# A change to a kernel

A Trainium2 kernel in raw Bass. Each change is traced through the code before it is run; then its result is given, and at the end why.

## The inputs

From the reference program:

~~~python
D_MODEL = 2048
BATCH = 1
SEQ = 256
DEPTH = 1
BRANCH_WIDTH = 1024
N_BRANCH = 3
GLA_HEADS = 4
GLA_DK = 128
GLA_DV = 256
GLA_RANK = 16
GLA_TAU = 16.0
GLA_CHUNK = 64
SWA_Q_HEADS = 16
SWA_KV_HEADS = 2
SWA_HEAD_DIM = 64
SWA_WINDOW = 128
MOBA_HEADS = 8
MOBA_HEAD_DIM = 128
MOBA_BLOCK = 256
MOBA_TOPK = 3
MOBA_Q_CHUNK = 16
DEEPNORM_ALPHA = (2 * DEPTH) ** 0.25
DEEPNORM_BETA = (8 * DEPTH) ** -0.25
LN_EPS = 1e-5
RMS_EPS = 1e-6
IN_SPLITS = (
    GLA_HEADS * GLA_DK, GLA_HEADS * GLA_DK, GLA_HEADS * GLA_DV, GLA_RANK, BRANCH_WIDTH,
    SWA_Q_HEADS * SWA_HEAD_DIM, SWA_KV_HEADS * SWA_HEAD_DIM, SWA_KV_HEADS * SWA_HEAD_DIM, BRANCH_WIDTH,
    MOBA_HEADS * MOBA_HEAD_DIM, MOBA_HEADS * MOBA_HEAD_DIM, MOBA_HEADS * MOBA_HEAD_DIM, BRANCH_WIDTH,
    N_BRANCH * D_MODEL,
)
VALUE_SEGMENTS = (2, 7, 11)
D_IN = sum(IN_SPLITS)
_first_inputs = first_inputs
_narrow_inputs = first_inputs
MIX_WIDTH = D_MODEL
CONV_CH = MIX_WIDTH // 2
CONV_GROUPS = 8
CHUNK = 64
def setup_inputs(seed=0):
    out = dict(first_inputs(seed))
    for name, value in second_inputs(seed + 1).items():
        if name != "x":
            out[name + "_2"] = value
    for name, value in third_inputs(seed + 2).items():
        if name != "x":
            out[name + "_3"] = value
    return out
def setup_inputs(seed=0):
    import zlib
    import numpy as np
    out = dict(_drawn_inputs(seed))
    spreads = {}
    factors = {'swa_sinks': 3.647, 'b_i_3': 6.288}
    for name, (base, spread) in spreads.items():
        noise = np.random.default_rng([zlib.crc32(name.encode()), seed]).standard_normal(out[name].shape)
        drawn = base * np.exp(spread * noise) if base else spread * noise
        out[name] = __import__('jax').numpy.asarray(drawn.astype(out[name].dtype))
    for name, factor in factors.items():
        out[name] = (out[name] * factor).astype(out[name].dtype)
    return out
~~~

## The kernel

This version passes the check below. Parts that the changes do not touch are left out, as marked.

~~~python
import math
from contextlib import ExitStack, contextmanager
import concourse.bass as bass
from concourse import mybir
import numpy as np
F32 = mybir.dt.float32
F32R = mybir.dt.float32r
I32 = mybir.dt.int32
ALU = mybir.AluOpType
ACT = mybir.ActivationFunctionType
AX = mybir.AxisListType.X
ds = bass.ds
P = 128
S = 256
D = 2048
KT = D // P
CH = 2
TW = 512
RING = 4
AHEAD = RING - 1
# ... lines 21 to 35 left out
CONV_W, SHORT_W, GD_H = 31, 4, 8
# ... lines 37 to 58 left out
R_CM = R_GLAG + 1
T_GDNW = 2
R_ALL = 64
# ... lines 62 to 67 stand in the diff
    BA, BA_OUT, GATES, CUM = 0, 8, 10, 14
    SHORT, BUILD, INVERSE, VALUES, OUT, CONV = 48, (92, 108), (118, 130), (124, 138), 142, 150
    def head(h):
        return Slots.BUILD[h // 4] + 2 * (h % 4)
class Count:
    def __init__(self):
        self.n, self.i, self.per = {}, None, {}
    def now(self, sem, k=0):
        v = self.n.get(sem, 0)
        self.n[sem] = v + k
        return v if self.i is None else v + self.i * self.per[sem]
    def next(self, sem, k=1):
        self.now(sem, k)
        return self.now(sem)
# ... lines 82 to 91 left out
class Section:
    def __init__(self, n, chunks, first, tiles, u0):
        self.n, self.chunks, self.first, self.tiles, self.u0 = n, chunks, first, tuple(tiles), u0
    def more(self, it):
        return it * (2 * self.chunks // RING)
    def chunk(self, u, c):
        return self.first + (u ^ self.u0) * self.chunks + c
# ... lines 99 to 101 left out
def plan_weights():
    first = [("aqk", 2), ("av", 2), ("bq", 2), ("bkv", 1), ("cqk", 4), ("cv", 2), ("ag", 2), ("bg", 2),
# ... lines 104 to 109 left out
    tiles, plan, widths, landed, u0 = [0, 0], {}, [], [], 0
    for name, n in order:
        chunks = {"down2": D_FF2 // P // CH, "down3": D_FF3 // P // CH}.get(name, KT // CH)
        plan[name] = Section(n, chunks, len(widths), tiles, u0)
        total = n * (chunks + BW // P // CH) if name == "merge" else n * chunks
        for c in range(total):
            widths.append(WIDTHS.get(name, TW))
            before = landed[-RING] if len(landed) >= RING else 0
# ... lines 118 to 125 left out
def tiles_of(eng, sec, unroll=False, opens=False, closes=False):
    n, a, b = sec.n, sec.u0, 1 - sec.u0
    pairs = n // 2 - closes
    alone = pairs if unroll else min(1, pairs) if opens else 0
    if pairs - alone == 1:
        alone = pairs
    for i in range(alone):
        yield 2 * i, a, i
        yield 2 * i + 1, b, i
    if alone < pairs:
        with eng.Fori(alone, pairs) as i:
            yield 2 * i, a, i
            yield 2 * i + 1, b, i
    if closes:
        yield 2 * pairs, a, pairs
        yield 2 * pairs + 1, b, pairs
    if n % 2:
        yield n - 1, a, pairs
def build(nc, I, out):
    plan, widths, landed = plan_weights()
    ctx = ExitStack()
    with ctx:
# ... lines 148 to 156 left out
        w_hi = sb("w_hi", [P, RING, CH, TW], F32R)
        w_lo = sb("w_lo", [P, RING, CH, TW], F32R)
        xT_at = free[0]
        x_both = sb("x_both", [P, KT, 2, S], F32R)
        x_hi, x_lo = x_both[:, :, 0], x_both[:, :, 1]
        xT = sb("xT", [P, 2 * KT, S], at=xT_at)
        xtok_at = free[0]
        xtok = sb("xtok", [P, 2, D])
        xtok_r = sb("xtok_r", [P, 2, D], F32R, xtok_at)
        ln_at = free[0]
        ln_gb = sb("ln_gb", [P, 2, D])
# ... lines 168 to 193 left out
        ps = ctx.enter_context(nc.psum_tensor("ps", [P, 8, 512], F32))
# ... lines 195 to 205 left out
        eps_ln, eps_rms, one, eps_diff = cols(0, 1), cols(1, 1), cols(2, 1), cols(3, 1)
# ... lines 207 to 211 left out
        stat = cols(72, 64)
        nmax, rsum, rinv, esink = ([cols(at + k, 4) for at in (136, 432)] for k in (0, 4, 8, 12))
        tokc = cols(160, 128)
# ... lines 215 to 218 left out
        w_used = [sem(f"w_used{s}") for s in range(RING)]
# ... lines 220 to 225 left out
        par_landed, ln_landed = sem("par_landed"), sem("ln_landed")
        out_written = sem("out_written")
        iotas, ident_ready = sem("iotas"), sem("ident_ready")
        dve_order, act_order = sem("dve_order"), sem("act_order")
        table_ready, tableT_ready, table_zeroed = sem("table_ready"), sem("tableT_ready"), sem("table_zeroed")
        xTp_ready, xTp_used = sem("xTp_ready"), sem("xTp_used")
        x_cols = sem("x_cols")
        half_done = sem("half_done")
        var_ready, std_ready, rstd_ready = sem("var_ready"), sem("std_ready"), sem("rstd_ready")
# ... lines 235 to 393 left out
        def _(sp):
# ... lines 395 to 397 left out
            def load(g, more, pieces):
                if g >= RING:
                    sp.wait_ge(lo_ready[g % RING], g // RING + more)
# ... lines 401 to 415 left out
            def parameters(c):
                if c == RING:
                    sp.wait_ge(table_zeroed, 1)
                if c < RING:
                    return
                for dst, src in params[5 * (c - RING):5 * (c - RING) + 5]:
                    sp.dma_start(dst, src).then_inc(par_landed, 16)
# ... lines 423 to 437 left out
            for j in range(4):
                for b in range(3):
                    gate_at, branch_at = C_MG + b * D + j * TW, j * TW
                    for c in range(MERGE):
                        g, more = sec.first + b * MERGE + c, j * (3 * MERGE // RING)
# ... lines 443 to 446 left out
                        if b == 0 and c == 2:
                            sp.wait_ge(tile_free[sec.u0], sec.tiles[sec.u0] + 3 * j)
# ... lines 449 to 451 left out
            tile_loads("wo", I["w_o"], 0)
            w = I["w_in_2"]
            sp.dma_start(ba_w, w[:, C_BA2:C_BA2 + 16].rearrange("(k p) c -> p k c", p=P)).then_inc(ba_landed, 16)
# ... lines 455 to 458 left out
            tile_loads("wout2", I["w_out_2"], 0, order=MIXED2)
            tile_loads("gu", I["w_gate_up_2"], 0, second=D_FF2)
            tile_loads("down2", I["w_down_2"], 0)
# ... lines 462 to 471 left out
            tile_loads("va", w, C_VA, 384)
            tile_loads("om", w, C_OM, 384)
# ... lines 474 to 484 stand in the diff
        posy = area(2048 + 3 * P, P)
        @block.gpsimd
# ... lines 487 to 494 left out
        def _(pe):
            n = Count()
            def products(out, left, right, start, stop):
                first = pe.matmul(out, left[0], right[0], start=start, stop=False)
                pe.matmul(out, left[0], right[1], start=False, stop=False)
# ... lines 500 to 506 stand in the diff
                    if opens is not None:
                        normed, base = opens
                        if not normed and c in (2, 4):
                            transpose_x(range(c + 2, c + 4), normed)
                        pe.wait_ge(xTp_used, base + c + 1)
                    chunk(g + c, more)
                    x = src(c, s)
                    if kind == "wide":
                        for k in range(CH):
                            for e in range(width // P):
                                first = pe.matmul(ps[:, at + e, :], w_hi[:, s, k, e * P:(e + 1) * P],
                                                  x_both[:, c * CH + k].rearrange("p h s -> p (h s)"), start=(c == 0 and k == 0), stop=False)
                                if k == 0 and e == 0:
                                    first.then_inc(w_used[(g + c - 1) % RING], 1)
                        if turning:
                            transpose_x(range(c + 1, c + 3), True)
                        for k in range(CH):
                            for e in range(width // P):
                                last = pe.matmul(ps[:, at + e, 0:S], w_lo[:, s, k, e * P:(e + 1) * P], x_hi[:, c * CH + k, :],
                                                 start=False, stop=(c == chunks - 1 and k == CH - 1))
# ... lines 527 to 545 stand in the diff
                        for e in range(width // P if kind == "F" else 2):
                            go, end = c == 0 and k == 0, c == chunks - 1 and k == CH - 1
                            if kind == "F":
                                out, go = ps[:, 2 * u + e // 2, (e % 2) * S:(e % 2) * S + S], go and e % 2 == 0
                                end = end and (e % 2 == 1 or e == width // P - 1)
                                wv = [v[:, s, k, e * P:(e + 1) * P] for v in (w_hi, w_lo)]
                                first, last = products(out, wv, [v[:, k, :] for v in x], go, end)
                            else:
                                out = ps[:, 2 * u + e, 0:width]
                                wv = [v[:, s, k, 0:width] for v in (w_hi, w_lo)]
                                first, last = products(out, [v[:, k, e * P:(e + 1) * P] for v in x], wv, go, end)
                            if k == 0 and e == 0 and g + c > 0:
                                first.then_inc(w_used[(g + c - 1) % RING], 1)
                        if c == chunks - 1 and k == CH - 1:
                            last.then_inc(tile_done[u], 1)
                        if side is not None and (halves or k == CH - 1):
# ... lines 562 to 573 stand in the diff
            def project_opening(name, normed=True, side=None, kind="F"):
                sec, base = plan[name], n.now(xTp_used)
                if normed:
                    pe.wait_ge(tile_free[sec.u0], sec.tiles[sec.u0])
                    keep_clock(sec.u0, 8)
                    transpose_x(range(2), normed)
                    keep_clock(sec.u0, 2)
                else:
                    transpose_x(range(4), normed)
                for t, u, it in tiles_of(pe, sec, side is not None, opens=True):
                    first = isinstance(t, int) and t == 0
# ... lines 585 to 587 left out
            def in_parts(parts):
                n.now(y_part, 4)
                def src(c, s):
                    pe.wait_ge(y_part, parts[c])
                    at = MIXED2[c] * CH
                    return [v[:, at:at + CH, :] for v in (y_hi, y_lo)]
                return src
            def project_pieces(name, ops, side=None):
# ... lines 596 to 600 left out
                for c in range(sec.chunks):
                    g = sec.first + c
                    chunk(g, 0)
                    for k in range(CH):
                        x = [v[:, c * CH + k, :] for v in (x_hi, x_lo)]
                        banks = set()
                        for kind, col, m, bank, at in ops:
                            w = [v[:, g % RING, k, col:col + m] for v in (w_hi, w_lo)]
                            for e in range(1 if kind == "F" else 2):
                                go = c == 0 and k == 0 and bank not in banks
                                end = c == sec.chunks - 1 and k == CH - 1 and (kind, col, e) == closes[bank]
                                if kind == "F":
                                    first, last = products(ps[0:m, bank, at:at + S], w, x, go, end)
                                else:
                                    first, last = products(ps[:, bank, at + e * m:at + e * m + m],
                                                           [v[:, e * P:(e + 1) * P] for v in x], w, go, end)
                                if not banks and k == 0 and g > 0:
                                    first.then_inc(w_used[(g - 1) % RING], 1)
                                banks.add(bank)
                    if c == sec.chunks - 1:
                        last.then_inc(tile_done[u], 1)
                    if side is not None and c % 2:
# ... lines 623 to 630 stand in the diff
                    for k in range(2):
                        for t in range(2):
                            last = pe.transpose(ps[:, 4 + g % 4, k * S + t * P:k * S + (t + 1) * P].bitcast(F32R),
                                                xtok_r[:, t, (2 * g + k) * P:(2 * g + k + 1) * P], ident_r[:])
                    last.then_inc(xTp_ready, 1)
            def attention_steps(seq):
                at = {k: n.now(k) for k in (logits_used, o_used, probs_ready, probsT_out)}
# ... lines 638 to 688 left out
            def inputs_of(A):
                if A.kind == "swa":
                    pe.wait_ge(root_ready, n.next(root_ready, 2))
# ... lines 692 to 769 left out
            def spread_scales(k, src, heads, at):
                pe.wait_ge(sq3_ready, k + 1)
                pe.wait_ge(o_used, n.now(o_used))
# ... lines 773 to 786 left out
            def first_mixers():
# ... lines 788 to 840 left out
                pe.wait_ge(sq_ready, n.next(sq_ready))
# ... lines 842 to 1018 left out
            hidden = lambda c, s: (h_hi[:, s], h_lo[:, s])
# ... lines 1020 to 1022 left out
            pe.wait_ge(xTp_used, n.now(xTp_used))
# ... lines 1024 to 1051 left out
            for j in range(4):
                for b in range(3):
                    it, g, more = 3 * j + b, sec.first + b * MERGE, j * (3 * MERGE // RING)
                    pe.wait_ge(tile_free[gate], sec.tiles[gate] + it)
                    tile("T", gate, g, more, sec.chunks, stationary(x_hi, x_lo), TW)
# ... lines 1057 to 1060 left out
                    tile("T", branch, g + sec.chunks, more, MERGE - sec.chunks, stationary(y1_hi, y1_lo, 8 * b), TW)
            def merged(c, s):
                if c == 2 and n.now(m_turned, 1) == 0:
# ... lines 1064 to 1079 stand in the diff
            project("vm", "T", width=384, side=side)
            project("qkc", "F", side=side)
            project("vc", "T", side=side)
            project("qka", "F", side=side)
            project("va", "T", width=384, side=side)
            project("om", "F", width=384, side=side)
            def mixed(c, s):
# ... lines 1087 to 1096 stand in the diff
            def link(ins):
                ins.then_inc(act_order, 1)
                act.wait_ge(act_order, n.next(act_order))
            for c in range(4):
                act.dma_start(xtok[:, :, c * TW:(c + 1) * TW], I["x"].rearrange("(t p) c -> p t c", p=P)[:, :, c * TW:(c + 1) * TW])\
                   .then_inc(x_landed[c], 16)
            def split(g, more=0, rows=None):
                s, width = g % RING, TW
                if isinstance(more, int):
                    g, more = g + more * RING, 0
                    if g >= len(widths):
                        return
                    width = widths[g]
                act.wait_ge(w_landed[s], landed[g] + more * 16)
                if g >= RING:
                    act.wait_ge(w_used[s], g // RING + more)
                last = act.activation(w_hi[:, s, :, 0:width], ring[:, s, :, 0:width], ACT.Copy)
# ... lines 1114 to 1132 stand in the diff
                def before(c):
                    if t is None:
                        if 0 < c < 3:
                            take_x(range(2 * c + 2, 2 * c + 4))
                    elif c in (0, 1):
                        take_x(range(2 * c, 2 * c + 2))
                    elif c in (3, 5):
# ... lines 1140 to 1143 left out
            def prime_hidden(name):
                for c in range(AHEAD):
                    s = (plan[name].first + c) % RING
                    act.activation(h_hi[:, s], hid[:, c * CH:(c + 1) * CH, :], ACT.Copy).then_inc(h_primed_hi, 1)
            def take_x(groups):
                for g in groups:
                    act.wait_ge(xTp_ready, n.next(xTp_ready))
                    act.activation(x_hi[:, 2 * g:2 * g + 2, :], ps[:, 4 + g % 4, :].rearrange("p (a s) -> p a s", a=2), ACT.Copy)\
                       .then_inc(xh_ready, 1)
            def load_ln(g, b):
                act.dma_start(ln_gb[:, 0, :], g.to_broadcast([P, D])).then_inc(ln_landed, 16)
                act.dma_start(ln_gb[:, 1, :], b.to_broadcast([P, D])).then_inc(ln_landed, 16)
# ... lines 1156 to 1164 left out
            def exp_steps(seq):
# ... lines 1166 to 1170 left out
                for s in range(4 * len(seq) + (8 if late else 6)):
                    g, u = (s - 2) // 4, (s - 2) % 4
                    if u < 2 and 0 <= g < len(seq):
# ... lines 1174 to 1178 left out
                        for t, (c0, c1) in enumerate(((0, P), (P, 384))):
# ... lines 1180 to 1184 left out
                            sums = {} if A.kind == "mlstm" else {"accum_out": rsum[e][:, k:k + 1]}
                            last = act.activation(A.p[:, u, c0:c1], A.sm[:, u, c0:c1], ACT.Exp,
                                                  bias=nmax[e][:, k:k + 1], **sums)
# ... lines 1188 to 1197 left out
            def third_mixers():
# ... lines 1199 to 1204 left out
                act.activation(t_ef, t_ef, ACT.Ln, bias=one).then_inc(log_ready, 1)
# ... lines 1206 to 1216 left out
                act.wait_ge(o_used, n.next(o_used, len(first_pairs) + mls.pairs))
# ... lines 1218 to 1259 left out
            def first_mixers():
# ... lines 1261 to 1264 left out
                act.activation(a_e[:, 0], a_e[:, 0], ACT.Ln, bias=one).then_inc(gla_act, 1)
# ... lines 1266 to 1294 left out
            def roots(dst, heads, scale, eps):
                for g in range(heads // 2):
                    act.wait_ge(ss_ready, n.next(ss_ready))
# ... lines 1298 to 1306 stand in the diff
                    take_x(range(2 * g, 2 * g + 2))
            def at_start(t):
                taken = opening(None)
                def before(c):
                    if t == 0:
                        taken(c)
                    elif c == 6:
# ... lines 1314 to 1339 left out
            for j in range(4):
                for b in range(3):
                    g, more = sec.first + b * MERGE + AHEAD, j * (3 * MERGE // RING)
                    for c in range(sec.chunks):
                        if c + AHEAD == sec.chunks - 1:
                            new = g - AHEAD + sec.chunks
                            act.wait_ge(lo_ready[new % RING], new // RING + more)
# ... lines 1347 to 1354 left out
                    for c in range(sec.chunks, MERGE):
                        split(g + c, more)
            def before_wo(c):
                if c == 2:
                    take_merged(3)
                if c == 4:
                    act.wait_ge(stage_over, 1)
# ... lines 1362 to 1369 stand in the diff
                sec = plan[name]
                for t, u, it in tiles_of(act, sec, opens=True, closes=True):
                    if isinstance(t, int) and t == sec.n - 2:
                        act.wait_ge(tile_free[1 - sec.u0], sec.tiles[1 - sec.u0] + 2)
                        prime_hidden("down2")
                    splits(sec, u, it, before=opening(t))
# ... lines 1376 to 1395 left out
            def second_mixers():
                for at in range(1000):
                    if at == 12:
# ... lines 1399 to 1401 left out
                        act.activation(t_e, t_e, ACT.Ln, bias=one).then_inc(gate_act, 1)
# ... lines 1403 to 1408 left out
                    for f in range(2):
                        if at == (90, 106)[f]:
                            act.wait_ge(sums2_ready, 3 + f)
                            act.activation(t_ln[:, f].rearrange("p w t c -> p (w t c)"), ps[:, 7, 16 * f:16 * f + 16], ACT.Ln,
                                           bias=eps_rms).then_inc(ln2_ready, 1)
# ... lines 1414 to 1442 left out
            def output_step(at):
# ... lines 1444 to 1454 left out
                if at == 9:
                    for half in range(2):
                        act.wait_ge(vn_mm, 5 + half)
                        r = d_osq[:, 4 * half:4 * half + 4].rearrange("p a s -> p (a s)")
                        act.activation(r, flat(4 + 2 * half), ACT.Ln, bias=eps_rms, scale=1.0 / (P * P)).then_inc(os_act, 1)
# ... lines 1460 to 1504 left out
            sec = plan["wout2"]
            def norm_rows(c):
                if c == 6:
                    act.wait_ge(stage_over, 2)
# ... lines 1509 to 1523 stand in the diff
                act.wait_ge(kif_landed, 32)
                act.activation(kif_hi[:], kif_w, ACT.Copy).then_inc(kif_hi_ready, 1)
            side = third_mixers()
            for t, u, it in tiles_of(act, plan["qkm"], True):
                splits(plan["qkm"], u, it, before=opening(t, third_rows), side=side if t else None)
            pass_by("qi", "vm", "qkc", "vc", "qka", "va", unroll=True, side=side)
            sec = plan["om"]
            for t, u, it in tiles_of(act, sec, True):
                splits(sec, u, it, side=side)
                act.wait_ge(tile_done[u], sec.taken(t)[1])
                act.activation(e_gate[:, 3 * t:3 * t + 3, :].rearrange("p a s -> p (a s)"),
                               ps[:, 2 * u:2 * u + 2, :].rearrange("p a s -> p (a s)")[:, 0:3 * S],
                               ACT.Sigmoid).then_inc(tile_free[u], 1)
# ... lines 1537 to 1544 stand in the diff
                    act.wait_ge(hid_ready, 2)
                    prime_hidden("down3")
                splits(sec, u, it, before=opening(t))
# ... lines 1548 to 1552 left out
                act.wait_ge(relu_done, t + 1)
                act.activation(hid[:, ds(4 * t, 4), :].rearrange("p a s -> p (a s)"), v, ACT.Square)\
                   .then_inc(hid_ready, 1)
# ... lines 1556 to 1563 stand in the diff
            def link(ins):
                ins.then_inc(dve_order, 1)
                dve.wait_ge(dve_order, n.next(dve_order))
# ... lines 1567 to 1570 left out
            def stt(o, a, s, b, op0, op1, **kw):
                return dve.scalar_tensor_tensor(o, a, s, b, op0, op1, **kw)
# ... lines 1573 to 1613 left out
            def split(g, more=0, rows=None):
                s, width = g % RING, TW
                if isinstance(more, int):
                    g, more = g + more * RING, 0
                    if g >= len(widths):
                        return
                    width = widths[g]
                dve.wait_ge(hi_ready[s], g // RING + 1 + more)
                last = tt(w_lo[:, s, :, 0:width], ring[:, s, :, 0:width], w_hi[:, s, :, 0:width].bitcast(F32), ALU.subtract)
                if rows is not None:
                    last = tt(h_lo[:, s], hid[:, rows:rows + CH, :], h_hi[:, s].bitcast(F32), ALU.subtract)
                last.then_inc(lo_ready[s], 1)
            def splits(sec, u, it, hidden=False, before=None, side=None, every=1, halves=False, final=False):
                for c in range(AHEAD, AHEAD + sec.chunks):
                    if before is not None:
# ... lines 1629 to 1635 stand in the diff
            def pass_by(*names, side=None, every=1):
                for name in names:
                    for t, u, it in tiles_of(dve, plan[name]):
                        splits(plan[name], u, it, side=side, every=every)
            def opening(t, name):
                def before(c):
# ... lines 1642 to 1651 left out
            def prime_hidden(name, times):
                for c in range(AHEAD):
                    s = (plan[name].first + c) % RING
                    dve.wait_ge(h_primed_hi, AHEAD * times + c + 1)
                    tt(h_lo[:, s], hid[:, c * CH:(c + 1) * CH, :], h_hi[:, s].bitcast(F32), ALU.subtract)\
                        .then_inc(h_primed, 1)
            def take_x(groups):
                for g in groups:
                    dve.wait_ge(xh_ready, n.next(xh_ready))
                    lo, hi = (v[:, 2 * g:2 * g + 2, :] for v in (x_lo, x_hi))
                    tt(lo, ps[:, 4 + g % 4, :].rearrange("p (a s) -> p a s", a=2), hi.bitcast(F32), ALU.subtract).then_inc(xTp_used, 1)
            def split_y(y, a, b):
                link(dve.tensor_copy(y_hi[:, a:b], y[:, a:b]))
                tt(y_lo[:, a:b], y[:, a:b], y_hi[:, a:b].bitcast(F32), ALU.subtract).then_inc(y_part, 1)
                dve.wait_ge(y_part, n.next(y_part))
# ... lines 1667 to 1685 left out
            def attention_steps(seq, scale, mask, y):
# ... lines 1687 to 1700 left out
                def lowered(g, u):
# ... lines 1702 to 1708 left out
                    else:
# ... lines 1710 to 1721 left out
                        stt(sm, ps[:, 4 + u, 0:384], scale(A), added, ALU.mult, ALU.add).then_inc(logits_used, 1)
# ... lines 1723 to 1732 left out
                def weights(g, u):
# ... lines 1734 to 1736 left out
                    if A.kind == "diff":
# ... lines 1738 to 1743 left out
                        stt(p0[:, P:384], p1[:, P:384], r[:, 3:4], p0[:, P:384], ALU.mult, ALU.add).then_inc(probs_ready, 1)
# ... lines 1745 to 1770 left out
                    if u < 2 and 0 <= g < len(seq) and (u == 1 or seq[g][0].outs == 2):
                        weights(g, u)
                    yield
# ... lines 1774 to 1797 stand in the diff
                    if t < sec.n - 1:
                        dve.wait_ge(tile_done[u], sec.tiles[u] + it + 1)
                        stt(xv, xv, ALPHA, ps[:, 2 * u:2 * u + 2, :], ALU.mult, ALU.add).then_inc(tile_free[u], 1)
                        dve.wait_ge(tile_free[u], sec.tiles[u] + it + 1)
                        dve.bn_stats(stat[:, 32 + 6 * t:38 + 6 * t], xv[:, 0])
                        dve.bn_stats(tokc[:, 6 * t:6 * t + 6], xv[:, 1])
# ... lines 1804 to 1824 stand in the diff
                for k in range(SHORT_W):
                    last = dve.tensor_copy(mcw[:, k, :].rearrange("p (a t) -> p a t", a=2),
                                           colp[:, 0:6, R_CM + 2 * k:R_CM + 2 * k + 2].rearrange("p t a -> p a t"))
# ... lines 1828 to 1847 left out
                stt(t_ef, t_lf, -1.0, t_lf, ALU.mult, ALU.min).then_inc(pre_ready, 1)
# ... lines 1849 to 1851 left out
                dve.tensor_reduce(lam[:, 0:2], lam_prod, AX, ALU.add).then_inc(lam_sum, 1)
# ... lines 1853 to 1902 left out
                dve.reciprocal(t_root[:, 0:12], t_root[:, 0:12]).then_inc(scale_ready, 1)
# ... lines 1904 to 1961 left out
            def lo_part3(k, a, b):
                dve.wait_ge(y3_hi, k)
                tt(y_lo[:, a:b], y3[:, a:b], y_hi[:, a:b].bitcast(F32), ALU.subtract).then_inc(y_part, 1)
            def first_mixers():
                yield
                dve.wait_ge(gla_mm, 1)
                for h in range(G_H):
                    tsc(a_b[:, h], ps[:, 4 + h // 2, (h % 2) * S:(h % 2 + 1) * S], colp[:, h, R_GLAB:R_GLAB + 1], ALU.add)\
                        .then_inc(dve_order, 1)
                dve.wait_ge(dve_order, n.next(dve_order, G_H))
                yield
                stt(a_e[:, 0], a_b, -1.0, a_b, ALU.mult, ALU.min).then_inc(gla_vec, 1)
# ... lines 1974 to 1992 left out
                def level_factors(lv):
                    half = 1 << lv
                    before, after = sides(a_b, lv)
# ... lines 1996 to 1998 left out
                    tt(right, after, mid, ALU.subtract).then_inc(gla_vec, 1)
# ... lines 2000 to 2053 left out
                dve.wait_ge(root_ready, n.next(root_ready, 2))
# ... lines 2055 to 2079 left out
            def at_start(t):
                def before(c):
# ... lines 2082 to 2156 left out
            def before_wo(c):
# ... lines 2158 to 2165 left out
            def hidden_up(name):
                sec = plan[name]
                for t, u, it in tiles_of(dve, sec, opens=True, closes=True):
# ... lines 2169 to 2171 left out
                    halves = whole(u ^ sec.u0, t + 1)
                    if u == sec.u0:
                        halves.then_inc(tile_free[u], 1)
                    else:
                        halves.then_inc(up_whole, 1)
# ... lines 2177 to 2179 left out
            def second_mixers():
                wide = wide_conv()
# ... lines 2182 to 2219 left out
            def wide_conv():
                for f in range(2):
                    for p in range(2):
                        before = n.now(wide_order, 2 * CONV_W)
                        for k in range(CONV_W):
                            for e in range(2):
# ... lines 2226 to 2229 left out
                                else:
                                    dve.wait_ge(wide_order, before + 2 * (k - 1) + e + 1)
# ... lines 2232 to 2234 left out
                        dve.wait_ge(wide_order, before + 2 * CONV_W)
            def narrow_step(at):
                if at == 0:
                    dve.wait_ge(ba_hi_ready, 1)
                    tt(ba_lo[:], ba_w, ba_hi[:].bitcast(F32), ALU.subtract).then_inc(ba_ready, 1)
# ... lines 2240 to 2242 left out
                if at == Slots.GATES:
# ... lines 2244 to 2246 left out
                    stt(t_e, t_ba, -1.0, t_ba, ALU.mult, ALU.min).then_inc(gate_pre, 1)
                if at == Slots.CUM:
# ... lines 2249 to 2251 left out
                    stt(t_g, t_x, -1.0, t_A.unsqueeze(1).to_broadcast([P, 2, 8]), ALU.mult, ALU.mult).then_inc(g_ready, 1)
# ... lines 2253 to 2268 left out
            def head_gates(f):
# ... lines 2270 to 2276 left out
                stt(t_gl[:, :, r], t_ln[:, f, 1], -0.5, t_lb[:, :, r], ALU.mult, ALU.add).then_inc(keys_ready, 1)
                dve.wait_ge(keys_ready, f + 1)
            def decays(h):
# ... lines 2280 to 2283 left out
                stt(dt[:, :, S:384], x[:, :, P:S], t_gk[:, 1, h:h + 1], causalT[:, S:384].unsqueeze(1).to_broadcast([P, 2, P]),
                    ALU.subtract, ALU.add).then_inc(dt_ready, 1)
# ... lines 2286 to 2331 left out
            def output_step(at):
# ... lines 2333 to 2335 left out
                if at == 2:
                    dve.wait_ge(vn_mm, 2)
                    dve.wait_ge(vb_ready, 2)
                    tt(d_vb[:, 1], d_vb[:, 1], flat(6), ALU.subtract).then_inc(vb_cut, 1)
# ... lines 2340 to 2347 left out
                if at == 10:
                    dve.wait_ge(os_act, 4)
                    stt(rows(8, 12), rows(8, 12), t_gw, root(0), ALU.mult, ALU.mult).then_inc(y2_done, 1)
# ... lines 2351 to 2362 left out
            def low_part(a, b, count):
                dve.wait_ge(y2_hi, count)
                tt(y_lo[:, a:b], y2[:, a:b], y_hi[:, a:b].bitcast(F32), ALU.subtract).then_inc(y_part, 1)
            def conv_norm_step(at):
                if at == 3:
                    dve.wait_ge(norm_mm, 1)
                    stt(c_acc, ps[:, 4:5, 0:S].to_broadcast([P, 8, S]), -1.0 / 1024, c_acc, ALU.mult, ALU.add).then_inc(norm_vec, 1)
# ... lines 2370 to 2416 left out
            for t, u, it in tiles_of(dve, sec, True):
                splits(sec, u, it, side=side)
# ... lines 2419 to 2422 left out
            layer_norm("wout3")
            for t, u, it in tiles_of(dve, plan["up3"], opens=True, closes=True):
                if isinstance(t, int) and t == plan["up3"].n - 2:
# ... lines 2426 to 2434 stand in the diff
    "gdn_dt_bias_2", "gdn_norm_w_2", "w_out_2", "ln1_g_2", "ln1_b_2", "w_gate_up_2", "w_down_2", "ln2_g_2",
    "ln2_b_2", "w_in_3", "conv_m_3", "b_i_3", "b_f_3", "m_norm_g_3", "lam_q1_3", "lam_k1_3", "lam_q2_3", "lam_k2_3",
# ... lines 2437 to 2457 left out
~~~

## The check

Each version is built for the chip and then run in the instruction-level simulator with its race detector on. The run must end, and the outputs must be finite and agree with the reference within bounds. A version can fail by a data race, a semaphore race, a deadlock, NaN or inf, wrong values, a read of memory that it has not written, or a refusal by the build. The simulator fills memory that was never written with NaN and refuses most reads of bytes that still belong to an earlier tile. The race detector takes semaphore waits and drains, with what follows from them, as order. Queue order serves between TensorE's matmuls and transposes, except in the row-tile case below; on another engine it does not order a compute instruction's write after an earlier compute instruction's read, whatever the distance. It also counts as data races, when nothing orders them, two engines on one PSUM bank and 32-partition quadrant, reads included; two matmuls from different row tiles of one tiling mode into one bank and quadrant; and two Pool instructions in which different Q7 cores both read or both write the same 16 partitions, the cores being counted from each operand's start partition. A wait on an engine's compute instruction covers its earlier compute instructions. Most reads of SBUF or PSUM bytes last written under another tensor's name are refused, padding included.

## Change 1, to the kernel above

~~~diff
--- before.py
+++ after.py
@@ -62,6 +62,7 @@
 MERGE = KT // CH + BW // P // CH
 WIDTHS = {"bkv": 2 * P, "va": 384, "vm": 384, "om": 384}
 W_KIF = 64 + 8 + 12
+LATE, LAST = 3, 4
 MIXED = (0, 1, 2, 6, 7, 3, 4, 5)
 MIXED2 = (4, 5, 0, 1, 2, 3, 6, 7)
 class Slots:
@@ -474,11 +475,12 @@
             tile_loads("wout3", I["w_out_3"], 0, order=MIXED)
             tile_loads("up3", I["w_up_3"], 0)
             tile_loads("down3", I["w_down_3"], 0)
-            for c in range(4):
-                sp.wait_ge(x_cols, 4 * 5 + c + 2)
-                sp.dma_start(out.rearrange("(t p) c -> p t c", p=P)[:, :, c * TW:(c + 1) * TW],
-                             xtok[:, :, c * TW:(c + 1) * TW]).then_inc(out_written, 16)
-            sp.wait_ge(out_written, 4 * 16)
+            for e in range(2):
+                for c in range(4):
+                    sp.wait_ge(x_cols, 4 * 10 + 4 * e + c + 1)
+                    sp.dma_start(out[e * P:(e + 1) * P, c * TW:(c + 1) * TW], xtok[:, e, c * TW:(c + 1) * TW])\
+                      .then_inc(out_written, 16)
+            sp.wait_ge(out_written, 8 * 16)
         posi = area(2048, P)
         posj = area(2048 + P, P)
         posx = area(2048 + 2 * P, P)
@@ -500,7 +502,7 @@
                 return first, pe.matmul(out, left[1], right[0], start=False, stop=stop)
             def chunk(g, more):
                 pe.wait_ge(lo_ready[g % RING], g // RING + 1 + more)
-            def tile(kind, u, g, more, chunks, src, width, opens=None, side=None, halves=False, at=0, normed_next=False):
+            def tile(kind, u, g, more, chunks, src, width, opens=None, side=None, halves=False, at=0, normed_next=0):
                 for c in range(chunks):
                     s = (g + c) % RING
                     turning = opens is not None and opens[0] and c in (1, 3, 5)
@@ -527,19 +529,21 @@
                         if c == chunks - 1:
                             last.then_inc(tile_done[u], 1)
                         continue
-                    if normed_next and c == chunks - 1:
+                    if c == chunks - normed_next:
+                        first_half = [(c, s, x)]
+                        for b in range(c + 1, chunks):
+                            chunk(g + b, more)
+                            first_half.append((b, (g + b) % RING, src(b, (g + b) % RING)))
                         for e in range(2):
-                            for k in range(CH):
-                                wv = [v[:, s, k, 0:width] for v in (w_hi, w_lo)]
-                                first, end = products(ps[:, 2 * u + e, 0:width], [v[:, k, e * P:(e + 1) * P] for v in x], wv,
-                                                      False, k == CH - 1)
-                                if k == 0 and e == 0:
-                                    first.then_inc(w_used[(g + c - 1) % RING], 1)
+                            for b, s, x in first_half:
+                                for k in range(CH):
+                                    wv = [v[:, s, k, 0:width] for v in (w_hi, w_lo)]
+                                    first, end = products(ps[:, 2 * u + e, 0:width], [v[:, k, e * P:(e + 1) * P] for v in x], wv,
+                                                          False, b == chunks - 1 and k == CH - 1)
+                                    if k == 0 and (b > c) == e:
+                                        first.then_inc(w_used[(g + b - 1) % RING], 1)
                             end.then_inc((half_done, tile_done[u])[e], 1)
-                        if side is not None:
-                            next(side)
-                            next(side)
-                        continue
+                        return
                     for k in range(CH):
                         if turning and k == 1:
                             transpose_x(range(c + 1, c + 3), True)
@@ -562,12 +566,12 @@
                             next(side)
             def stationary(hi, lo, at=0):
                 return lambda c, s: [v[:, at + c * CH:at + (c + 1) * CH, :] for v in (hi, lo)]
-            def project(name, kind, src=stationary(x_hi, x_lo), width=TW, side=None, unroll=False, halves=False, norm=False):
+            def project(name, kind, src=stationary(x_hi, x_lo), width=TW, side=None, unroll=False, halves=False, norm=0):
                 sec = plan[name]
-                for t, u, it in tiles_of(pe, sec, unroll or norm or side is not None):
+                for t, u, it in tiles_of(pe, sec, unroll or norm > 0 or side is not None):
                     pe.wait_ge(tile_free[u], sec.tiles[u] + it)
                     tile(kind, u, sec.chunk(u, 0), sec.more(it), sec.chunks, src, width, side=side, halves=halves,
-                         normed_next=norm and t == sec.n - 1)
+                         normed_next=norm if t == sec.n - 1 else 0)
             def keep_clock(u, times):
                 for i in range(times):
                     pe.matmul(ps[:, 2 * u, 0:S], ident, upper[:, 0:S], start=True, stop=True)
@@ -623,8 +627,12 @@
                         next(side)
             def transpose_x(groups, normed):
                 for g in groups:
-                    if normed and (g % 2 == 0 or g == 1):
-                        pe.wait_ge(x_cols, n.next(x_cols))
+                    if normed and g < 2:
+                        pe.wait_ge(x_cols, n.now(x_cols) + 3 + g)
+                    elif normed and g % 2 == 0:
+                        pe.wait_ge(x_cols, n.now(x_cols) + 2 + g)
+                        if g == 6:
+                            n.now(x_cols, 10)
                     elif g % 2 == 0 and not normed:
                         pe.wait_ge(x_landed[g // 2], 16)
                     pe.wait_ge(xTp_used, max(0, n.now(xTp_used, 1) - 3))
@@ -1064,16 +1072,16 @@
                     turn_merged(3)
                 pe.wait_ge(m_split, c // 2 + 1)
                 return stationary(m_hi, m_lo)(c, s)
-            project("wo", "T", merged, norm=True)
+            project("wo", "T", merged, norm=LATE)
             project_opening("cvg0")
             side = second_mixers()
             project("cvg1", "F", side=side, halves=True)
             project("qkv", "F", side=side, halves=True)
             project("z", "F", side=side, halves=True)
-            project("wout2", "T", in_parts((1, 1, 2, 2, 3, 3, 4, 4)), side=side, halves=True, norm=True)
+            project("wout2", "T", in_parts((1, 1, 2, 2, 3, 3, 4, 4)), side=side, halves=True, norm=LATE)
             project_opening("gu", kind="wide")
             pe.wait_ge(h_primed, AHEAD)
-            project("down2", "T", hidden, norm=True)
+            project("down2", "T", hidden, norm=LATE)
             side = third_mixers()
             project_opening("qkm", side=side)
             project("qi", "F", side=side)
@@ -1087,10 +1095,10 @@
                 pe.wait_ge(y_part, n.now(y_part) + (2, 3, 5, 5, 5, 5, 6, 6)[c])
                 at = MIXED[c] * CH
                 return [v[:, at:at + CH, :] for v in (y_hi, y_lo)]
-            project("wout3", "T", mixed, norm=True)
+            project("wout3", "T", mixed, norm=LATE)
             project_opening("up3", kind="wide")
             pe.wait_ge(h_primed, 2 * AHEAD)
-            project("down3", "T", hidden, norm=True)
+            project("down3", "T", hidden, norm=LAST)
         @block.scalar
         def _(act):
             n = Count()
@@ -1114,19 +1122,22 @@
                 if rows is not None:
                     last = act.activation(h_hi[:, s], hid[:, rows:rows + CH, :], ACT.Copy)
                 last.then_inc(hi_ready[s], 1)
-            def splits(sec, u, it, hidden=False, before=None, side=None, every=1, halves=False, final=False):
+            def splits(sec, u, it, hidden=False, before=None, side=None, every=1, halves=False, final=False, normed=False):
                 for c in range(AHEAD, AHEAD + sec.chunks):
                     if before is not None:
                         before(c - AHEAD)
+                    if normed and c == AHEAD + sec.chunks - 2:
+                        ln_root(0)
                     split(sec.chunk(u, c), sec.more(it), c % sec.chunks * CH if hidden and not (final and c >= sec.chunks) else None)
                     if side is not None and (c - AHEAD) % every == every - 1:
                         next(side)
                         if halves:
                             next(side)
-            def pass_by(*names, hidden=False, unroll=False, side=None, every=1):
+            def pass_by(*names, hidden=False, unroll=False, side=None, every=1, norm=False):
                 for name in names:
                     for t, u, it in tiles_of(act, plan[name], unroll):
-                        splits(plan[name], u, it, hidden, side=side, every=every, final=hidden and t == plan[name].n - 1)
+                        last = norm and t == plan[name].n - 1
+                        splits(plan[name], u, it, hidden, side=side, every=every, final=hidden and last, normed=last)
             def root_table():
                 act.activation(stat[:, 62:63], one, ACT.Sqrt)
             def opening(t, then=None):
@@ -1298,9 +1309,9 @@
                     last = act.activation(dst[:, 2 * g:2 * g + 2, :].rearrange("p a s -> p (a s)"), ps[:, 4 + g % 4, :],
                                           ACT.Sqrt, bias=eps, scale=scale)
                     last.then_inc(root_ready, 1)
-            def ln_roots():
+            def ln_root(e):
                 act.wait_ge(var_ready, n.next(var_ready))
-                act.activation(stat[:, 28:30], stat[:, 26:28], ACT.Sqrt, bias=eps_ln).then_inc(std_ready, 1)
+                act.activation(stat[:, 28 + e:29 + e], stat[:, 3 + 2 * e:4 + 2 * e], ACT.Sqrt, bias=eps_ln).then_inc(std_ready, 1)
             for g in range(AHEAD):
                 split(g)
                 if g < 2:
@@ -1362,8 +1373,8 @@
                     load_ln(I["ln_g"], I["ln_b"])
                     root_table()
             for t, u, it in tiles_of(act, plan["wo"], True):
-                splits(plan["wo"], u, it, before=before_wo if t == 0 else None)
-            ln_roots()
+                splits(plan["wo"], u, it, before=before_wo if t == 0 else None, normed=t == plan["wo"].n - 1)
+            ln_root(1)
             def cross_half(u):
                 act.activation(f_sg[:, u], ps[:, 4 * u:4 * u + 4, S:2 * S], ACT.Copy).then_inc(cross_out, 1)
             def hidden_gate(name):
@@ -1509,15 +1520,15 @@
                     load_ln(I["ln1_g_2"], I["ln1_b_2"])
                     root_table()
             for t, u, it in tiles_of(act, sec, True):
-                splits(sec, u, it, before=norm_rows if t == 0 else None, side=side, halves=True)
-            ln_roots()
+                splits(sec, u, it, before=norm_rows if t == 0 else None, side=side, halves=True, normed=t == sec.n - 1)
+            ln_root(1)
             hidden_gate("gu")
             u, count = plan["gu"].taken(plan["gu"].n - 1)
             act.wait_ge(tile_free[u], count)
             load_ln(I["ln2_g_2"], I["ln2_b_2"])
             root_table()
-            pass_by("down2", hidden=True, unroll=True)
-            ln_roots()
+            pass_by("down2", hidden=True, unroll=True, norm=True)
+            ln_root(1)
             def third_rows():
                 for r, name in enumerate(("lam_q1_3", "lam_k1_3", "lam_q2_3", "lam_k2_3")):
                     act.dma_start(lam_rows[:, r], I[name].to_broadcast([P, 64])).then_inc(lam_landed, 16)
@@ -1537,8 +1548,8 @@
             hi_part3(3, 9, 12)
             load_ln(I["ln1_g_3"], I["ln1_b_3"])
             root_table()
-            pass_by("wout3", unroll=True)
-            ln_roots()
+            pass_by("wout3", unroll=True, norm=True)
+            ln_root(1)
             sec = plan["up3"]
             for t, u, it in tiles_of(act, sec, opens=True, closes=True):
                 if isinstance(t, int) and t == sec.n - 2:
@@ -1556,8 +1567,8 @@
             act.wait_ge(hid_ready, sec.n)
             load_ln(I["ln2_g_3"], I["ln2_b_3"])
             root_table()
-            pass_by("down3", hidden=True, unroll=True)
-            ln_roots()
+            pass_by("down3", hidden=True, unroll=True, norm=True)
+            ln_root(1)
         @block.vector
         def _(dve):
             n = Count()
@@ -1629,7 +1640,7 @@
                         before(c - AHEAD)
                     if side is not None and (c - AHEAD) % every == every - 1:
                         next(side)
-                    if not final or c < AHEAD + sec.chunks - 1:
+                    if not final or c < AHEAD + sec.chunks - 2:
                         split(sec.chunk(u, c), sec.more(it), c % sec.chunks * CH if hidden and not (final and c >= sec.chunks) else None)
                     if halves and side is not None:
                         next(side)
@@ -1774,24 +1785,35 @@
             def inverse_roots(dst, heads):
                 dve.wait_ge(root_ready, n.next(root_ready, heads // 2))
                 link(dve.reciprocal(dst, dst))
-            def centred(c):
-                for t in range(2):
-                    xv = xtok[:, t, c * TW:(c + 1) * TW]
-                    last = stt(xv, xv, stat[:, 2 + 2 * t:3 + 2 * t], ln_gb[:, 0, c * TW:(c + 1) * TW], ALU.subtract, ALU.mult)
-                last.then_inc(dve_order, 1)
-            def scaled(c, parts=1):
-                dve.wait_ge(dve_order, n.next(dve_order))
+            def centred(c, e):
+                xv = xtok[:, e, c * TW:(c + 1) * TW]
+                stt(xv, xv, stat[:, 2 + 2 * e:3 + 2 * e], ln_gb[:, 0, c * TW:(c + 1) * TW], ALU.subtract, ALU.mult)\
+                    .then_inc(dve_order, 1)
+            def scaled(c, e, parts=1):
                 wide = TW // parts
                 for a in range(c * TW, (c + 1) * TW, wide):
-                    for t in range(2):
-                        xv = xtok[:, t, a:a + wide]
-                        last = stt(xv, xv, stat[:, 28 + t:29 + t], ln_gb[:, 1, a:a + wide], ALU.mult, ALU.add)
-                    last.then_inc(x_cols, 1)
-            def normed_cols(c):
-                centred(c)
-                scaled(c)
-            def layer_norm(name, hidden=False, before=None, side=None):
+                    xv = xtok[:, e, a:a + wide]
+                    stt(xv, xv, stat[:, 28 + e:29 + e], ln_gb[:, 1, a:a + wide], ALU.mult, ALU.add).then_inc(x_cols, 1)
+            def normed_cols(c, halves=(0, 1)):
+                for e in halves:
+                    centred(c, e)
+                dve.wait_ge(dve_order, n.next(dve_order, len(halves)))
+                for e in halves:
+                    scaled(c, e)
+            def norm_half(e, sums, parts):
+                at = stat[:, 2 + 2 * e:4 + 2 * e]
+                dve.bn_aggr(at, sums).then_inc(var_ready, 1)
+                dve.wait_ge(var_ready, n.next(var_ready))
+                if e == 0:
+                    dve.wait_ge(ln_landed, n.next(ln_landed, 32))
+                centred(0, e)
+                dve.wait_ge(std_ready, n.next(std_ready))
+                dve.reciprocal(stat[:, 28 + e:29 + e], stat[:, 28 + e:29 + e]).then_inc(dve_order, 1)
+                dve.wait_ge(dve_order, n.next(dve_order, 2))
+                scaled(0, e, parts)
+            def layer_norm(name, hidden=False, before=None, side=None, ends=False):
                 sec = plan[name]
+                parts = 1 if ends else 2
                 for t, u, it in tiles_of(dve, sec, True):
                     splits(sec, u, it, hidden, before=before if t == 0 else None, side=side, halves=True, final=t == sec.n - 1)
                     xv = xtok[:, :, t * TW:(t + 1) * TW]
@@ -1804,21 +1826,18 @@
                         continue
                     dve.wait_ge(half_done, n.next(half_done))
                     link(stt(xv[:, 0], xv[:, 0], ALPHA, ps[:, 2 * u, :], ALU.mult, ALU.add))
-                    dve.bn_stats(stat[:, 32 + 6 * t:38 + 6 * t], xv[:, 0])
+                    link(dve.bn_stats(stat[:, 32 + 6 * t:38 + 6 * t], xv[:, 0]))
+                    norm_half(0, stat[:, 32:56], parts)
+                    if ends:
+                        for c in range(1, 4):
+                            normed_cols(c, (0,))
+                    else:
+                        split(sec.chunk(u, AHEAD + sec.chunks - 2), sec.more(it))
                     dve.wait_ge(tile_done[u], sec.tiles[u] + it + 1)
                     stt(xv[:, 1], xv[:, 1], ALPHA, ps[:, 2 * u + 1, :], ALU.mult, ALU.add).then_inc(tile_free[u], 1)
                     dve.wait_ge(tile_free[u], sec.tiles[u] + it + 1)
-                    last = dve.bn_stats(tokc[:, 6 * t:6 * t + 6], xv[:, 1])
-                link(last)
-                dve.bn_aggr(stat[:, 2:4], stat[:, 32:56])
-                link(dve.bn_aggr(stat[:, 4:6], tokc[:, 0:24]))
-                dve.tensor_copy(stat[:, 26:28], stat[:, 3:6:2]).then_inc(var_ready, 1)
-                dve.wait_ge(ln_landed, n.next(ln_landed, 32))
-                centred(0)
-                dve.wait_ge(std_ready, n.next(std_ready))
-                dve.reciprocal(stat[:, 28:30], stat[:, 28:30]).then_inc(rstd_ready, 1)
-                dve.wait_ge(rstd_ready, n.next(rstd_ready))
-                scaled(0, 2)
+                    link(dve.bn_stats(tokc[:, 6 * t:6 * t + 6], xv[:, 1]))
+                    norm_half(1, tokc[:, 0:24], parts)
             def third_mixers():
                 dve.wait_ge(kif_hi_ready, 1)
                 tt(kif_lo[:], kif_w, kif_hi[:].bitcast(F32), ALU.subtract).then_inc(kif_ready, 1)
@@ -2426,9 +2445,9 @@
                     prime_hidden("down3", 1)
                 splits(plan["up3"], u, it, before=opening(t, "up3"))
                 whole(u ^ plan["up3"].u0, plan["gu"].n + t + 1).then_inc(tile_free[u], 1)
-            layer_norm("down3", hidden=True)
+            layer_norm("down3", hidden=True, ends=True)
             for c in range(1, 4):
-                normed_cols(c)
+                normed_cols(c, (1,))
 _INS = [
     "x", "w_in", "gla_w_up", "gla_b", "gla_norm_g", "swa_sinks", "b_merge", "w_branch", "w_o", "ln_g", "ln_b", "w_in_2",
     "conv_dw_w_2", "conv_dw_b_2", "conv_ln_g_2", "conv_ln_b_2", "gdn_conv_w_2", "gdn_A_log_2",
~~~

### Trace

1. Hunks in order.
- `LATE, LAST = 3, 4` are new.
- SP output: 8 DMAs, waits on `x_cols` at 40+4e+c+1, `out_written` to 128.
- PE `tile`: the last `normed_next` chunks become two row-half passes over banks 2u and 2u+1; touches `w_used`, `half_done`, `tile_done`.
- `project`: `norm` becomes a count.
- `transpose_x`: new `x_cols` thresholds, advance of 10.
- Calls: four with `LATE`, `down3` with `LAST`.
- ACT: `ln_root(e)` on stat 28+e, half 0 before split index AHEAD+chunks-2.
- DVE: `splits` with `final` skips two indices; per-half `centred`/`scaled`, `norm_half`, `ends`; closing `normed_cols(c, (1,))`.

2. Output counts. A norm that does not end gives 2 (half 0, parts 2) + 2 (half 1), then `normed_cols` for columns 1 to 3 at 2 each, if the left-out opening still calls it thrice: 10. Four such norms make 40. In `down3`, parts=1: e=0 column 0 gives 41, columns 1 to 3 give 42 to 44, e=1 column 0 gives 45, then 46 to 48. SP waits 41 to 44 for e=0 and 45 to 48 for e=1. The DMAs copy exactly those halves, and 8*16=128 matches. Output closes.

3. Norm statistics. `link(bn_stats)` waits for the last statistic of half 0, which covers the earlier ones. `bn_aggr` writes stat 2:4 or 4:6 and increments `var_ready`. ACT reads stat 3 or 5 after that wait and writes 28 or 29; DVE waits `std_ready`. In `norm_half`, the `dve_order` wait of 2 counts `centred` and the reciprocal. Column 0 of half e is therefore ordered before `scaled`. `ln_landed` is taken once, at e=0, for both DMAs. This closes.

4. Do the `transpose_x` thresholds cover their columns? `now(sem)` returns the base. Group 0 waits base+3: half 0 gives 1 and 2, half 1 gives 3 (columns 0 to 255), correct. Group 1 waits base+4, correct. Group 2 reads column block 1, whose increments are 5 and 6, but waits base+2+2=4. Group 4 waits 6 where block 2 ends at 8; group 6 waits 8 where block 3 ends at 10. Each is two short. PE has also waited `xTp_used` at base+2 (then base+4, base+6) in the opening tile, and that is a DVE increment. If DVE runs `normed_cols(1)` before `take_x` of groups 0 and 1, that wait supplies the order; if after, PE reads `xtok_r` while DVE writes it. The body of DVE's `opening` is left out, so the race is strongly suspected but not proved here.

5. `tile` with LATE=3, chunks 8, in `wo`. At c=5 the loop executes `chunk(g + 6)` and `chunk(g + 7)` before the c=5 products. ACT's split of chunk g has `act.wait_ge(w_used[s], g // RING + more)`, which needs chunk g-4 released. Chunk 7 needs chunk 3, released by the first product of chunk 4. That was issued at c=4, so both waits pass. Pass e=0 reads all three chunks into bank 2u. The increments: b=5 at e=0 releases chunk 4; b=6 and 7 at e=1 release 5 and 6. Chunk 5's last read is in e=1 before the b=6 product. This closes for the ring.

6. Does LATE deadlock with the norm? `half_done` fires at the end of e=0. ACT has split index 8 (needs chunk 4, released at e=0), then waits `var_ready` in `ln_root(0)`. DVE performs `norm_half(0)`, gets `std_ready`, then splits index 9 = AHEAD+8-2, which needs chunk 5 released in e=1. PE's e=1 needs no further split. No cycle there. Index 10 is left to DVE code that is left out, as the old last index was.

7. PSUM in the late tile. Bank 2u is read by DVE only after `half_done`, while PE writes bank 2u+1 in e=1. DVE reads 2u+1 after `tile_done[u]`. Different banks, so no collision. `start` is False throughout, and the banks were opened at c=0, so accumulation continues.

8. `down3` with LAST=4. Let N be its chunk count. At c=N-4, PE has `first_half = [(c, s, x)]` and then, before any product of c, executes
`for b in range(c + 1, chunks): chunk(g + b, more)`,
so b = N-3, N-2, N-1. The last is `pe.wait_ge(lo_ready[(g+N-1)%4], ...)`. The DVE split for that chunk waits `hi_ready`, which ACT gives only after its split. ACT first waits for `w_used` of that slot, shared with chunk N-5, since (N-1)-4 = N-5.

9. Who releases chunk N-5? `first.then_inc(w_used[(g + b - 1) % RING], 1)` with b=N-4, at e=0 and k=0: `(b > c) == e` is False == 0, true. That product stands after the `chunk` loop. At c=N-5 the ordinary code releases only N-6.

10. Does the count have slack? Chunk 0 is released by the product of chunk 1, as the first increment on slot 0, and chunk 4 waits for 1: exact. `g + c > 0` leaves out only the nonexistent chunk -1. So the count on N-5's slot is exactly one short while PE waits.

11. Could any other line break it? In `split`, integer `more` is folded into g; N-1 is within `widths`, so no early return. `if g >= RING` holds. ACT's index N-1 precedes `ln_root(0)` at N+1. DVE's `final` skip begins at N+1, so it waits on hi for N-1. PE waits DVE, DVE waits ACT, ACT waits PE's unissued product. The cycle is independent of timing and arises in the last tile of `down3` at t=3.

12. Weighing. The ring cycle with LAST=4 is certain on every schedule. The short `x_cols` thresholds would be met earlier in time but hang on the left-out DVE opening, so they rank below. The forecast is a hang in the last `down3` tile, with a data race on `xtok` as the alternative.

Verdict before the run: it deadlocks (chance of passing: 3 in 100).

### Result

The version failed with a data race.

~~~text
RaceCondition: Single-core race (core 0)
READ(xtok_r_55) without proper synchronization with prior op WRITE(xtok_54) which is DVE instruction #771, but this READ is only synchronized with DVE instructions through #769.
Prior Instruction I-25227 : DVE TensorScalarPtr out=[dt.float32@xtok_54_set+512:[[4096, 128], [1, 512]]] in=[dt.float32@xtok_54_set+512:[[4096, 128], [1, 512]], dt.float32@small_77_set+74:[[512, 128], [1, 1]], dt.float32@ln_gb_56_set+512:[[4096, 128], [1, 512]]] op0=AluOpType.subtract reverse0=False op1=AluOpType.mult reverse1=False apply_transpose=False is_tensor_scalar_addr=False is_scalar_tensor_tensor=True is_tensor_tensor_scan=False negate_second_output=False  update:S[dve_order]++1
Current Instruction I-8732 :  PE Matmult wait:S[xTp_used]>=7 out=[dt.float32r@ps_set+3072:[[4096, 128], [1, 128]]] in=[dt.float32r@ident_r_68_set:[[128, 128], [1, 128]], dt.float32r@xtok_r_55_set+512:[[4096, 128], [1, 128]]] start_tensor_calc=True stop_tensor_calc=True is_transpose=True tile_size=(128, 128) tile_position=(0, 0) 
~~~

## Trying a fix

Step 4 found it: DVE's column-1 `centred` writes `xtok_54+512`, instruction #771; PE's group-2 transpose reads `xtok_r_55+512` with DVE order only through #769. Each `2 + g` must become `4 + g`. Steps 8 to 11's ring cycle in `down3` remains and needs chunk waits inside pass 0.

~~~diff
--- before.py
+++ after.py
@@ -533,8 +533,9 @@
                         first_half = [(c, s, x)]
                         for b in range(c + 1, chunks):
-                            chunk(g + b, more)
                             first_half.append((b, (g + b) % RING, src(b, (g + b) % RING)))
                         for e in range(2):
                             for b, s, x in first_half:
+                                if e == 0 and b > c:
+                                    chunk(g + b, more)
                                 for k in range(CH):
                                     wv = [v[:, s, k, 0:width] for v in (w_hi, w_lo)]
@@ -631,5 +632,5 @@
                         pe.wait_ge(x_cols, n.now(x_cols) + 3 + g)
                     elif normed and g % 2 == 0:
-                        pe.wait_ge(x_cols, n.now(x_cols) + 2 + g)
+                        pe.wait_ge(x_cols, n.now(x_cols) + 4 + g)
                         if g == 6:
                             n.now(x_cols, 10)
~~~

Groups 2, 4 and 6 now wait for base+6, 8 and 10, after both halves of their columns. In `down3` the first product of chunk N-4 releases N-5 before PE waits for N-1, so the ring moves and `LAST` stays 4. The risk is that the left-out DVE opening counts `x_cols` differently, or that another fault was hidden; ten per norm fits SP's thresholds, so a pass is likely. Chance of passing: 85 in 100.

The patched version passed the check.

The run confirms the two edits together, though the patched version was not run on a chip. The patch cures the race: PE now waits for the blocks it reads, the order that the threshold was meant to give. `LATE`, `LAST` and the half passes all stay. No run tested the threshold edit without the ring edit, so the `down3` hang rests on the code. That the left-out opening adds six increments was a guess, and the pass fits it.

## Why change 1 failed

The rule comes from the code: a read of `xtok_r` must be ordered after the last write of the columns it reads, and the `x_cols` wait is meant to give that order, at the last increment for those columns. Before the change, each `n.next(x_cols)` asked for exactly that. A chip could compute wrong values: the Trainium skill's page "Trainium Architecture — The Big Picture" says engines run in parallel and synchronize only through semaphores, so PE could transpose raw or merely centred values.

The trace in hindsight. Step 4 found the short thresholds but left them as "strongly suspected but not proved", and step 12 ranked them below the `down3` cycle. The printed code gave more support. The old `n.next(x_cols)` at group 2 required the third increment, which was block 1's, and the new wait of base+4 drops that demand. The only other cover considered, `xTp_used` at base+2, counts `take_x` of groups 0 and 1 and does not name block 1. Whether DVE normalised block 1 before that stood in left-out lines; the message shows that this order was missing. Step 12 also let certainty outweigh position: the race lies in the opening after `wo`, long before the last `down3` tile.

The cycle of steps 8 to 11 holds on recount, but no run showed it: the race stopped the first check, and the patched version removes it. There `chunk(g + b, more)` stands inside the e=0 loop, so the wait for chunk N-1 comes after the product that releases chunk N-5.

To carry over. When a change alters how many increments each block gives to a semaphore, recompute every consumer's threshold as the last increment for the bytes it reads, unless another wait already gives that order. Rank a shortfall by where it is first met in the program, ahead of a hang that comes stages later.
